# A change to a kernel

A Trainium2 kernel in raw Bass. Each change is traced through the code before it is run; then its result is given, and at the end why.

## The inputs

From the reference program:

~~~python
D_MODEL = 1024
BATCH = 1
SEQ = 256
DEPTH = 2
BLOCK_Q = 128
EPS = 1e-6
NEG = -1e30
D_FF = 2816
MLA_HEADS = 8
MLA_Q_RANK = 256
MLA_KV_RANK = 128
MLA_NOPE = 64
MLA_ROPE = 32
MLA_V = 64
ROPE_THETA = 10000.0
SWA_HEADS = 8
SWA_KV_HEADS = 2
SWA_HD = 64
SWA_WINDOW = 128
NSA_HEADS = 8
NSA_KV_HEADS = 2
NSA_HD = 64
NSA_CMP_LEN = 32
NSA_CMP_STRIDE = 16
NSA_CMP_HIDDEN = 128
NSA_SEL_LEN = 64
NSA_TOPK = 16
NSA_WINDOW = 512
NSA_FORCE = 1e4
DIFF_HEADS = 4
DIFF_HD = 64
N_BUCKETS = 32
MAX_DIST = 128
N_BIAS_HEADS = SWA_HEADS + NSA_HEADS + DIFF_HEADS
N_BRANCH = 4
BRANCH_W = 512
IN_COLS = sum(COL_SIZES)
N_MIXERS = 2
N_ATTN_LAYERS = (DEPTH + 1) // 2
N_RET_LAYERS = DEPTH // 2
NORM_EPS = 1e-6
N_NORMS = 6
DILATED_GROUPS = ((128, 1), (512, 4), (2048, 16))
N_GROUPS = len(DILATED_GROUPS)
H_A = 16
DH_A = 64
D_A = H_A * DH_A
ATTN_IN_COLS = N_GROUPS * 3 * D_A
BLK = 64
NEG_INF = -1e30
NUM_BUCKETS = 32
REL_MAX_DISTANCE = 1024
H_R = 4
DK_R = D_MODEL // H_R
D_V = H_R * DV_R
def setup_inputs(seed=0):
    out = dict(first_inputs(seed))
    for name, value in second_inputs(seed + 1).items():
        if name != "x":
            out[name + "_2"] = value
    return out
def setup_inputs(seed=0):
    import zlib
    import numpy as np
    out = dict(_drawn_inputs(seed))
    spreads = {}
    factors = {'mla_q_norm': 5.474, 'swa_sinks': 3.882}
    for name, (base, spread) in spreads.items():
        noise = np.random.default_rng([zlib.crc32(name.encode()), seed]).standard_normal(out[name].shape)
        drawn = base * np.exp(spread * noise) if base else spread * noise
        out[name] = jnp.asarray(drawn.astype(out[name].dtype))
    for name, factor in factors.items():
        out[name] = (out[name] * factor).astype(out[name].dtype)
    return out
~~~

## The kernel

This version passes the check below. Parts that the changes do not touch are left out, as marked.

~~~python
from contextlib import ExitStack
import math
import numpy as np
import concourse.bass as bass
from concourse import mybir
F32 = mybir.dt.float32
BF16 = mybir.dt.bfloat16
F32R = mybir.dt.float32r
ALU = mybir.AluOpType
ACT = mybir.ActivationFunctionType
AX_X = mybir.AxisListType.X
P = 128
# ... lines 13 to 126 left out
def build(nc, stream, x_rows, norm_gT_2, gains_2, table_2, pick_2, ret_const, decay, norm_gT, mla_gT, sinks, posT, lam, subln, table_1, consts, flip_dram, pick_1, out):
    ctx = ExitStack()
    with ctx:
        def sb(name, shape, dt=F32):
            return ctx.enter_context(nc.sbuf_tensor(name, shape, dt))
        def sem(name):
            return ctx.enter_context(nc.semaphore(name))
# ... lines 134 to 212 left out
        probs_sb = work_all[:, 0:768].rearrange("p (n c) -> p n c", n=2)
# ... lines 214 to 258 left out
        table_masked = sem("table_masked")
        vec_ready = sem("vec_ready")
        vec_copied = sem("vec_copied")
        vec_stored = sem("vec_stored")
        hankel_in = sem("hankel_in")
        bias_psum = sem("bias_psum")
        bias_ready = sem("bias_ready")
        filled = sem("filled")
        dve_chain = sem("dve_chain")
        h_in = sem("h_in")
        part_ready = sem("part_ready")
        h_ready = sem("h_ready")
        final_added = sem("final_added")
        h_squared = sem("h_squared")
        h_mean = sem("h_mean")
        r_ready = sem("r_ready")
        diag_ready = sem("diag_ready")
        row_psum = sem("row_psum")
        row_ready = sem("row_ready")
        perm_psum = sem("perm_psum")
        perm_ready = sem("perm_ready")
        y_squared = sem("y_squared")
        y_mean = sem("y_mean")
        ry_ready = sem("ry_ready")
        gu_scaled = sem("gu_scaled")
        down_hi = sem("down_hi")
        hi_back = sem("hi_back")
        lo_back = sem("lo_back")
        xT_ready = sem("xT_ready")
        uT_dve_ready = sem("uT_dve_ready")
        uT_act_ready = sem("uT_act_ready")
        gu_ready = sem("gu_ready")
        silu_ready = sem("silu_ready")
        prod_ready = sem("prod_ready")
        hid_hi_ready = sem("hid_hi_ready")
        hi_ready = sem("hi_ready")
        lo_ready = sem("lo_ready")
        hidden_ready = sem("hidden_ready")
        piece_ready = sem("piece_ready")
        piece_act_out = sem("piece_act_out")
        piece_dve_out = sem("piece_dve_out")
        mla_squares = sem("mla_squares")
        mla_mean = sem("mla_mean")
        mla_inv = sem("mla_inv")
        mla_normed = sem("mla_normed")
        mla_cT_psum = sem("mla_cT_psum")
        mla_cT = sem("mla_cT")
        mla_roped = sem("mla_roped")
        gains_in = sem("gains_in")
        params_2_in = sem("params_2_in")
        table_2_masked = sem("table_2_masked")
        vec_2_ready = sem("vec_2_ready")
        vec_2_copied = sem("vec_2_copied")
        vec_2_stored = sem("vec_2_stored")
        flip_2_in = sem("flip_2_in")
        hankel_2_in = [sem(f"hankel_2_in_{n}") for n in range(4)]
        head_scored = sem("head_scored")
        max_2_ready = sem("max_2_ready")
        scores_2 = sem("scores_2")
        exp_2_done = sem("exp_2_done")
        turned_2 = sem("turned_2")
        pT_2_ready = sem("pT_2_ready")
        out_2 = sem("out_2")
        stored_2 = sem("stored_2")
        ret_const_in = sem("ret_const_in")
        decay_exp = sem("decay_exp")
        decay_one_minus = sem("decay_one_minus")
        decay_ln = sem("decay_ln")
        decay_ready = sem("decay_ready")
        ret_rotated = sem("ret_rotated")
        ret_scores = sem("ret_scores")
        ret_exp = sem("ret_exp")
        ret_inner = sem("ret_inner")
        ret_y = sem("ret_y")
        ret_moments = sem("ret_moments")
        ret_inv = sem("ret_inv")
        ret_swish = sem("ret_swish")
        ret_head = sem("ret_head")
        gates_ready = sem("gates_ready")
        y_diff_ready = sem("y_diff_ready")
# ... lines 339 to 344 stand in the diff
        cmp_gelu = sem("cmp_gelu")
        cmp_kv = sem("cmp_kv")
        cmp_kv_out = sem("cmp_kv_out")
        cmp_spread = sem("cmp_spread")
        cmp_vB = sem("cmp_vB")
        cmp_scores = sem("cmp_scores")
        cmp_shifted = sem("cmp_shifted")
        cmp_exp = sem("cmp_exp")
        cmp_probs = sem("cmp_probs")
        cmp_pT_psum = sem("cmp_pT_psum")
        cmp_pT = sem("cmp_pT")
        lam_sums = sem("lam_sums")
        lam_exps = sem("lam_exps")
        scores_ready = sem("scores_ready")
        biased = sem("biased")
        negmax_ready = sem("negmax_ready")
        exp_done = sem("exp_done")
        probs_turned = sem("probs_turned")
        pT_ready = sem("pT_ready")
        attn_out = sem("attn_out")
        diff_sq = sem("diff_sq")
        diff_inv = sem("diff_inv")
        gb_ready = sem("gb_ready")
        gate_scaled = sem("gate_scaled")
        sig_ready = sem("sig_ready")
        merged = sem("merged")
        x_stored = sem("x_stored")
        block = ctx.enter_context(nc.Block())
        H_DMAS = 4
        PARAM_DMAS = 6
        def layer_slot(l):
            return l * C_LAYER
        def mix_slot(l):
            return l * C_LAYER + C_FFN
        C2 = DEPTH * C_LAYER
        MIX_2 = [C_DIL, C_RET]
        HEADS_2 = 16
        NU2 = HEADS_2 * TT
        def layer_slot_2(i):
            return C2 + i * (2 * C_FFN + C_DIL)
        PIECES_DIL = 2 * (N_T + TT * C_A + 8 + MLA_H)
        PIECES_RET = PIECES_DIL + 8 * 8 + 4
        RET_PIECES = ([("qk", t) for t in range(16)] + [("row", 0, n) for n in range(8)]
                      + [("row", 1, n) for n in range(8)]
                      + [("row", 2, n) for n in range(8)] + [("turn", 0, n) for n in range(2)]
                      + [("row", 3, n) for n in range(8)] + [("turn", 1, n) for n in range(2)]
                      + [("turn", 2, n) for n in range(2)] + [("turn", 3, n) for n in range(2)])
        def dilated_copy(g):
            n, bank = (g - PIECES_DIL) % 8, ps[:, 6 + g % 2, :]
            b = ((g - PIECES_DIL) // 8) % 2
            if n < 6:
                return qkD[:, b, n, :], bank[:, 0:SEQ], (HD ** -0.5 if n % 2 == 0 else 1.0)
            return vD[:, b, n - 6, :], bank[:, 0:A_COLS], n - 6
        def dilated_turn_copy(g):
            kp, bank = g - (PIECES_DIL + 64), ps[:, 6 + g % 2, :]
            return (mT_2[:, 2 * kp:2 * kp + 2, :].rearrange("p k (j r) -> p k r j", r=4),
                    bank.rearrange("p (k r j) -> p k r j", k=2, r=4), None)
        def retention_copy(g):
            what, bank = RET_PIECES[g - PIECES_RET], ps[:, 6 + g % 2, :]
            if what[0] == "qk":
                return qkT[:, what[1], :], bank[:, 0:SEQ], 1.0
            hh, n = what[1:]
            if what[0] == "turn":
                k = 4 * hh + 2 * n
                return yT_2[:, k:k + 2, :].rearrange("p k t -> p (k t)"), bank, None
            a, tt = n // 2, n % 2
            return (None, (hh, a, tt), bank)
        def retention_row_parts(hh, a, tt, bank):
            out, o = [], a * A_COLS
            while o < (a + 1) * A_COLS:
                end = min((a + 1) * A_COLS, 1024 if o < 1024 else 1536)
                src = bank[:, o - a * A_COLS:end - a * A_COLS]
                out.append((swish[hh % 2][:, tt, o:end] if o < 1024 else vH[hh % 2][:, tt, o - 1024:end - 1024], src))
                o = end
            return out
        def units():
            out = []
            for n in range(8):
                out.append(dict(kind="mla", k=QK_M, scale=QK_M ** -0.5, bias=20, head=n))
            for n in (0, 4, 1, 5, 2, 6, 3, 7):
                out.append(dict(kind="swa", k=HD, scale=HD ** -0.5, bias=n, head=n))
            for n in range(8):
                out.append(dict(kind="diff", k=HD, scale=HD ** -0.5, bias=16 + n // 2, head=n // 2, map=n % 2))
            for kind in ("sel", "win"):
                for n in (0, 4, 1, 5, 2, 6, 3, 7):
                    out.append(dict(kind=kind, k=HD, scale=HD ** -0.5, bias=8 + n, head=n))
            return out
        UNITS = units()
        NU = len(UNITS)
        PAIRS = NU // 2
        def jobs(t):
            return 1 if UNITS[2 * t]["kind"] == "diff" else 2
        JOBS_LAYER = sum(jobs(t) for t in range(PAIRS))
        def jobs_before(l, t):
            return l * JOBS_LAYER + sum(jobs(n) for n in range(t))
# ... lines 440 to 452 left out
        def pair_soft(l, t):
            return soft[:, (l * PAIRS + t) % 2, :, :, :]
# ... lines 455 to 602 left out
        def _(pe):
# ... lines 604 to 836 left out
            def turn(l, t):
# ... lines 838 to 849 left out
                for j in range(jobs(t - 1)):
                    n = jobs_before(l, t - 1) + j
                    pe.wait_ge(probs_normed, n + 1)
                    if l or t > 1:
                        pe.wait_ge(pT_ready, jobs_before(l, t - 1))
                    for b in range(3):
                        last = pe.transpose(ps[:, 2 + j, b * P:(b + 1) * P], probs_sb[:, j, b * P:(b + 1) * P], ident)
# ... lines 857 to 895 left out
            def attention(l):
                for t in range(STEPS):
                    if 1 <= t <= PAIRS:
                        turn(l, t)
                    if t < PAIRS:
# ... lines 901 to 910 left out
                    if 1 <= t <= PAIRS:
# ... lines 912 to 1176 left out
        def _(act):
            def take_high(c):
# ... lines 1179 to 1181 left out
                act.activation(split_part(c, high(c)), split_part(c, ring[:, c % NS, :]), ACT.Copy)\
                    .then_inc(hi_ready, 1)
            def take_high_back(c):
                act.wait_ge(ring_used, emptied_before(c))
                act.activation(high(c)[:, 2 * D:], ring[:, c % NS, 2 * D:], ACT.Copy).then_inc(hi_back, 1)
            def norm(p, gain, residues=False):
# ... lines 1188 to 1195 left out
                for k in range(KD):
                    act.wait_ge(xT_ready, 4 * p + k // 2 + 1)
                    dst, src = turned_places(uTh, k, turned_psum(p, k), residues)
                    act.activation(dst, src, ACT.Copy, scale=gain[:, k:k + 1]).then_inc(uT_act_ready, 1)
                square(1)
            def ffn(f, c0):
                def tile(g, i=None):
# ... lines 1203 to 1209 left out
                    act.activation(high(c)[:, 2 * D:3 * D], ring[:, c % NS, 2 * D:3 * D], ACT.Copy).then_inc(down_hi, 1)
# ... lines 1211 to 1213 left out
                    act.activation(hid_hi[:, g % 2, :], prod[:, g % 2, :], ACT.Copy).then_inc(hid_hi_ready, 1)
                    if c + 2 < N_SLOTS:
# ... lines 1216 to 1218 left out
                        act.activation(high(c)[:, 0:2 * D], ring[:, c % NS, 0:2 * D], ACT.Copy).then_inc(hi_ready, 1)
# ... lines 1220 to 1226 left out
            def square_outputs(q):
                for n in range(4):
                    act.wait_ge(part_ready, 4 * q + n + 1)
                    act.activation(ps[:, 4 + n, :], ps[:, n, :], ACT.Square, scale=D ** -0.5,
                                   accum_out=y_sq[:, n // 2, n % 2:n % 2 + 1]).then_inc(y_squared, 1)
            def copy_2(g, where):
# ... lines 1233 to 1236 left out
                if dst is None:
                    hh, a, tt = src
                    for dst, part in retention_row_parts(hh, a, tt, token):
                        last = act.activation(dst, part, ACT.Copy, scale=r_tok[:, tt:tt + 1])
                elif token is None:
                    last = act.activation(dst, src, ACT.Copy)
                else:
                    last = act.activation(dst, src, ACT.Copy, scale=r_tok[:, token:token + 1])
# ... lines 1245 to 1265 left out
            def retention(c0):
# ... lines 1267 to 1273 left out
                def decay(hh):
                    if hh:
                        act.wait_ge(ret_inner, hh)
                    for d in range(2):
                        last = act.activation(decays[:, d, :], rel[:, d, :], ACT.Exp,
                                              scale=lg[:, 4, 4 * d + hh:4 * d + hh + 1])
# ... lines 1280 to 1283 left out
                    s, v = piece_copied(PIECES_RET + RET_PIECES.index(("row", hh, 0)) + 6)
                    act.wait_ge(s, v)
                    act.activation(swish[hh % 2][:, :, :], swish[hh % 2][:, :, :], ACT.Silu).then_inc(ret_swish, 1)
                act.wait_ge(ret_const_in, 16)
                act.wait_ge(decay_ready, 1)
                copies(16)
                decay(0)
                copies(8)
                swishes(0)
                for hh in range(RH):
                    if hh:
                        act.wait_ge(ret_head, hh)
                    if hh + 1 < RH:
                        copies(8)
                        swishes(hh + 1)
                    if hh:
                        copies(2)
                    if hh + 1 < RH:
                        decay(hh + 1)
                copies(2)
            def copy_piece(l, what, n, place, scale=None):
                dst, src = place
                act.wait_ge(piece_ready, piece(l, what, n) + 1)
                if scale is None:
                    act.activation(dst, src, ACT.Copy).then_inc(piece_act_out, 1)
                else:
                    act.activation(dst, src, ACT.Copy, scale=scale).then_inc(piece_act_out, 1)
            def projections(l):
                c0 = mix_slot(l)
                def copy_rows(a):
                    for n in (2 * a, 2 * a + 1):
                        copy_piece(l, "row", n, row_place(n), r_tok[:, n % TT:n % TT + 1])
                copy_rows(0)
                act.wait_ge(*piece_copied(piece(l, "row", 1)))
                for tt in range(TT):
                    for j, (o, w) in enumerate(((0, 256), (256, 128))):
                        last = act.activation(xn[:, tt, o:o + w], row[:, tt, o:o + w], ACT.Square,
                                              accum_out=ssq[:, 2 * j + tt:2 * j + tt + 1])
                last.then_inc(mla_squares, 1)
                take_high(c0 + 2)
                copy_rows(1)
                take_high(c0 + 3)
                copy_rows(2)
                take_high(c0 + T_SLOTS[0])
                copy_rows(3)
                act.wait_ge(*piece_copied(piece(l, "row", 7)))
                act.activation(gates[:, :, :], row[:, :, ROW["gate"]:ROW["gate"] + 24], ACT.Tanh,
                               scale=0.5).then_inc(gates_ready, 1)
                if l == 0:
                    act.wait_ge(lam_sums, DEPTH)
                    for n in range(DEPTH):
                        last = act.activation(nlam[:, n, 0:2], nlam[:, n, 2:4], ACT.Exp)
                    last.then_inc(lam_exps, 1)
                take_high(c0 + T_SLOTS[1])
                take_high(c0 + T_SLOTS[2])
                take_high(c0 + T_SLOTS[3])
                for n in range(0, 8, 2):
                    copy_piece(l, "up", n, up_place(n))
                for n in range(0, 8, 2):
                    copy_piece(l, "head", n, head_place(n))
                take_high(c0 + T_SLOTS[4])
            def compress(l, t):
                if t == 1:
                    act.wait_ge(cmp_hidden, l + 1)
                    act.activation(hidC[:, 0, :], ps[:, 2, 0:2 * NC], ACT.Gelu_apprx_tanh)
                    act.activation(hidC[:, 1, :], ps[:, 3, 0:2 * NC], ACT.Gelu_apprx_tanh).then_inc(cmp_gelu, 1)
                elif t == 5:
                    act.wait_ge(cmp_shifted, l + 1)
                    act.activation(ce[:, :, :, :], cs[:, :, :, :], ACT.Exp).then_inc(cmp_exp, 1)
            def exps(l, t):
                if t or l:
                    act.wait_ge(probs_turned, jobs_before(l, t))
                s = pair_soft(l, t)
                for j, u in enumerate(UNITS[2 * t:2 * t + 2]):
                    a = l * NU + 2 * t + j
                    x, p = biased_sb[:, j, :], probs_sb[:, j, :]
                    act.wait_ge(negmax_ready, a + 1)
                    act.activation(p[:, 0:P], x[:, 0:P], ACT.Exp, bias=s[:, 1, j, 0:1], accum_out=s[:, 2, j, 0:1])
                    last = act.activation(p[:, P:3 * P], x[:, P:3 * P], ACT.Exp, bias=s[:, 1, j, 1:2],
                                          accum_out=s[:, 2, j, 1:2])
# ... lines 1364 to 1369 stand in the diff
                    if l or t:
                        act.wait_ge(attn_out, jobs_before(l, t))
                    act.activation(pT_sb[:, j, :], ps[:, 2 + j, 0:3 * P], ACT.Copy).then_inc(pT_ready, 1)
            def gate(l, m):
                g = gates_before(m)
                act.wait_ge(gate_scaled, 32 * l + g + 1)
                act.activation(gate_place(m), gate_in[:, g % 2, :], ACT.Tanh, scale=0.5).then_inc(sig_ready, 1)
            def copy_outputs(l, t):
                if branch_copy(t) is None:
                    return
                dst, src = branch_copy(t)
                act.wait_ge(attn_out, jobs_before(l, t + 1))
                act.activation(dst.rearrange("p f t -> p (f t)"), src, ACT.Copy).then_inc(branch_in, 1)
            def copy_diff(l):
                for fp in range(2):
                    act.wait_ge(diff_turned, 2 * l + fp + 1)
                    act.activation(yT[0][:, 2 * fp:2 * fp + 2, :].rearrange("p f t -> p (f t)"), ps[:, 2 + fp, :],
                                   ACT.Copy).then_inc(branch_in, 1)
            def attention(l):
                for t in range(STEPS):
                    if 1 <= t <= PAIRS:
                        copy_pT(l, t - 1)
                    if t and merge_at(2 * t - 1) is not None:
# ... lines 1393 to 1398 stand in the diff
                        take_high(mix_slot(l) + SPLIT_STEPS[t])
                    compress(l, t)
                    if merge_at(2 * t) is not None:
                        gate(l, merge_at(2 * t))
                    if t == 14:
                        copy_diff(l)
                gate(l, merge_at(2 * STEPS - 1))
            def decay_exponents():
                act.wait_ge(params_2_in, 16 * 3)
                act.activation(lg[:, 1, :], lg[:, 0, :], ACT.Exp).then_inc(decay_exp, 1)
                act.wait_ge(decay_one_minus, 1)
                act.activation(lg[:, 3, :], lg[:, 2, :], ACT.Ln).then_inc(decay_ln, 1)
            for c in range(2):
                take_high(c)
            for l in range(DEPTH):
                norm(3 * l + 0, norm_g[:, l, 0, :])
                ffn(2 * l, layer_slot(l))
                take_high_back(layer_slot(l) + C_FFN)
                norm(3 * l + 1, norm_g[:, l, 1, :])
                take_high_back(layer_slot(l) + C_FFN + 1)
                act.wait_ge(r_ready, 3 * l + 2)
                projections(l)
                attention(l)
                for j in range(2):
                    take_high(layer_slot(l + 1) - C_FFN + j)
                norm(3 * l + 2, norm_g[:, l, 2, :])
                ffn(2 * l + 1, layer_slot(l + 1) - C_FFN)
            for n in range(4):
                tt, cols = n // 2, slice(512 * (n % 2), 512 * (n % 2) + 512)
                act.wait_ge(final_added, n + 1)
                act.activation(xn[:, tt, cols], h[:, tt, cols], ACT.Square, scale=D ** -0.5,
                               accum_out=y_sq[:, tt, n % 2:n % 2 + 1]).then_inc(y_squared, 1)
            for i in range(DEPTH):
                norm(6 + 3 * i, norm_g2[:, i, 0, :])
                ffn(4 + 2 * i, layer_slot_2(i))
                take_high_back(layer_slot_2(i) + C_FFN)
                square_outputs(6 + 3 * i)
                norm(7 + 3 * i, norm_g2[:, i, 1, :], residues=i == 0)
                if i == 0:
                    dilated(layer_slot_2(i) + C_FFN)
                    decay_exponents()
                else:
                    act.wait_ge(r_ready, 7 + 3 * i + 1)
                    retention(layer_slot_2(i) + C_FFN)
                for j in range(2):
                    take_high(layer_slot_2(i) + C_FFN + MIX_2[i] + j)
                square_outputs(7 + 3 * i)
                norm(8 + 3 * i, norm_g2[:, i, 2, :])
                ffn(5 + 2 * i, layer_slot_2(i) + C_FFN + MIX_2[i])
                square_outputs(8 + 3 * i)
        @block.vector
        def _(dve):
            chain = [0]
            def link(ins):
                chain[0] += 1
                ins.then_inc(dve_chain, 1)
                dve.wait_ge(dve_chain, chain[0])
            def take_low(c):
                dve.wait_ge(hi_ready, SPLIT_INDEX[c] + 1)
                dve.tensor_tensor(split_part(c, ring_lo[:, c % NS, :]), split_part(c, ring[:, c % NS, :]),
                                  split_part(c, high(c).bitcast(F32)), ALU.subtract).then_inc(lo_ready, 1)
            def take_low_back(c):
                dve.wait_ge(hi_back, BACK_SLOTS.index(c) + 1)
                dve.tensor_tensor(ring_lo[:, c % NS, 2 * D:], ring[:, c % NS, 2 * D:],
                                  high(c)[:, 2 * D:].bitcast(F32), ALU.subtract).then_inc(lo_back, 1)
            def norm(p, gain, residues=False, backs=()):
                for k in range(KD):
                    dve.wait_ge(uT_act_ready, KD * p + (k // 2) * 2 + 2)
                    dst, src = turned_places(uTl, k, turned_psum(p, k), residues)
                    hi = uTh[:, k, :].bitcast(F32)
                    if residues:
                        hi = hi.rearrange("p (r j) -> p j r", r=4)
                    dve.scalar_tensor_tensor(dst, src, gain[:, k:k + 1], hi, ALU.mult,
                                             ALU.subtract).then_inc(uT_dve_ready, 1)
                for c in backs[:1]:
                    take_low_back(c)
                dve.wait_ge(h_squared, 2 * (p + 1))
                dve.tensor_scalar(h_sq[:, :], h_sq[:, :], 1.0 / D, EPS, ALU.mult, ALU.add).then_inc(h_mean, 1)
                dve.wait_ge(r_ready, p + 1)
                for tt in range(TT):
# ... lines 1479 to 1704 left out
            def projections(l):
# ... lines 1706 to 1757 left out
                dve.engine_nop().then_inc(mla_roped, 1)
# ... lines 1759 to 1774 left out
                                  ap=[parts, [1, CMP_LEN], [SEQ, 2], [CMP_STRIDE, NC]])
                dve.tensor_tensor(blk, windows, pos[:, l, :].rearrange("p (l a b) -> p l a b", a=1, b=1)
                                  .to_broadcast([P, CMP_LEN, 2, NC]), ALU.add).then_inc(blocks_ready, 1)
            def compress(l, t):
                r = 8 * NC
                cs16 = cs.rearrange("p t h c -> p (t h) c")
                ce16 = ce.rearrange("p t h c -> p (t h) c")
                if t == 2:
                    dve.wait_ge(cmp_kv, l + 1)
                    dve.tensor_copy(cmps[:, 0:2 * NC], ps[:, 2, 64:64 + 2 * NC])
                    dve.tensor_copy(vc[0:NC, :], ps[0:NC, 2, 128:256]).then_inc(cmp_kv_out, 1)
                elif t == 3:
                    dve.wait_ge(cmp_spread, l + 1)
                    spread = ps[0:r, 2, 256:384].rearrange("p (k g d) -> p k g d", k=2, g=1).to_broadcast([r, 2, 4, HD])
                    own = head_of_row.rearrange("p (k g d) -> p k g d", k=2, d=1).to_broadcast([r, 2, 4, HD])
                    dve.tensor_tensor(vB[0:r, :, :, :].rearrange("p g k d -> p k g d"), spread, own,
                                      ALU.mult).then_inc(cmp_vB, 1)
                elif t == 4:
                    dve.wait_ge(cmp_scores, l + 1)
                    for kv in range(2):
                        for tt in range(TT):
                            last = dve.scalar_tensor_tensor(
                                cs[:, tt, 4 * kv:4 * kv + 4, :],
                                ps[:, 2 + kv, tt * 4 * NC:(tt + 1) * 4 * NC].rearrange("p (h c) -> p h c", h=4),
                                HD ** -0.5, cmp_neg[:, tt:tt + 1, :].to_broadcast([P, 4, NC]), ALU.mult, ALU.add)
                    link(last)
                    link(dve.tensor_reduce(cden[:, 0, :], cs16, AX_X, ALU.max))
                    dve.tensor_tensor(cs16, cs16, cden[:, 0, :].unsqueeze(2).to_broadcast([P, 16, NC]),
                                      ALU.subtract).then_inc(cmp_shifted, 1)
                elif t == 6:
                    dve.wait_ge(cmp_exp, l + 1)
                    for tt in range(TT):
                        last = dve.tensor_tensor(ce[:, tt, :, :], ce[:, tt, :, :],
                                                 cmp_ok[:, tt:tt + 1, :].to_broadcast([P, 8, NC]), ALU.mult)
                    link(last)
                    link(dve.tensor_reduce(cden[:, 1, :], ce16, AX_X, ALU.add))
                    link(dve.scalar_tensor_tensor(cden[:, 0, :], cden[:, 1, :], 0.0, cden[:, 1, :], ALU.is_equal, ALU.add))
                    link(dve.reciprocal(cden[:, 2, :], cden[:, 0, :]))
                    link(dve.tensor_tensor(cden[:, 1, :].rearrange("p (t h) -> p t h", t=TT),
                                           cden[:, 2, :].rearrange("p (t h) -> p t h", t=TT),
                                           gates[:, :, 0:24:3], ALU.mult))
                    dve.tensor_tensor(ce16, ce16, cden[:, 1, :].unsqueeze(2).to_broadcast([P, 16, NC]),
                                      ALU.mult).then_inc(cmp_probs, 1)
                elif t == 7:
                    dve.wait_ge(cmp_pT_psum, l + 1)
                    dve.tensor_copy(pcT[0:r, :], ps[0:r, 2, 0:SEQ]).then_inc(cmp_pT, 1)
            def bias_max(l, t):
                soft_ = pair_soft(l, t)
                for j, u in enumerate(UNITS[2 * t:2 * t + 2]):
                    a, b = l * NU + 2 * t + j, u["bias"]
                    dve.wait_ge(scores_ready, a + 1)
                    if a >= 2:
                        dve.wait_ge(exp_done, a - 1)
                    x, s = biased_sb[:, j, :], soft_[:, :, j, :]
                    dve.tensor_tensor_reduce(x[:, 0:P], ps[:, j, 0:P], bias[:, b, P:SEQ], u["scale"], NEG, ALU.add, ALU.max,
                                             accum_out=s[:, 0, 0:1])
                    dve.tensor_tensor_reduce(x[:, P:3 * P], ps[:, j, P:3 * P], bias[:, b, :], u["scale"], NEG, ALU.add,
                                             ALU.max, accum_out=s[:, 0, 1:2]).then_inc(biased, 1)
                    dve.wait_ge(biased, a + 1)
                    floor = sink[:, l, u["head"]:u["head"] + 1] if u["kind"] == "swa" else NEG
                    dve.tensor_scalar(s[:, 1, :], s[:, 0, :], floor, -1.0, ALU.max, ALU.mult).then_inc(negmax_ready, 1)
            def normalise(l, t):
                u, s = UNITS[2 * t], pair_soft(l, t)
                den, c = s[:, 2, :, :], s[:, 0, :, :]
                dve.wait_ge(exp_done, l * NU + 2 * t + 2)
                if u["kind"] == "swa":
                    link(dve.tensor_tensor(den, den, s[:, 3, :, :], ALU.add))
                link(dve.reciprocal(c, den))
                if u["kind"] in ("sel", "win"):
                    o = 3 * u["head"] + (1 if u["kind"] == "sel" else 2)
                    link(dve.tensor_tensor(c, c, gates[:, :, o:o + 13:12].rearrange("p t h -> p h t"), ALU.mult))
                elif u["kind"] == "diff":
                    link(dve.tensor_scalar(c[:, 1, :], c[:, 1, :], nlam[:, l, 2:3], None, ALU.mult))
                    x, y = probs_sb[:, 0, :], probs_sb[:, 1, :]
                    parts = (slice(0, P), slice(P, 3 * P))
                    for tt in range(TT):
                        last = dve.tensor_scalar(y[:, parts[tt]], y[:, parts[tt]], c[:, 1, tt:tt + 1], None, ALU.mult)
                    link(last)
                    for tt in range(TT):
                        last = dve.scalar_tensor_tensor(x[:, parts[tt]], x[:, parts[tt]], c[:, 0, tt:tt + 1],
# ... lines 1855 to 1864 stand in the diff
                if part == 0:
                    dve.wait_ge(attn_out, jobs_before(l, 12))
                    link(dve.tensor_copy(yR[:, 3, :, :], ps[:, 4:4 + TT, :]))
                    dve.engine_nop().then_inc(diff_taken, 1)
                else:
                    link(dve.tensor_tensor(sq, y, y, ALU.mult))
                    link(dve.tensor_reduce(ssq[:, 0:8], sq, AX_X, ALU.add))
                    dve.tensor_scalar(ssq[:, 0:8], ssq[:, 0:8], 1.0 / P, EPS, ALU.mult, ALU.add).then_inc(diff_sq, 1)
                    dve.wait_ge(diff_inv, l + 1)
                    link(dve.tensor_tensor(y, y, rsq[:, 0:8].unsqueeze(2).to_broadcast([P, 8, P]), ALU.mult))
                    dve.scalar_tensor_tensor(y, y, 1.0 - lam_init(l), sub[:, l:l + 1, :].to_broadcast([P, 8, P]),
                                             ALU.mult, ALU.mult).then_inc(y_diff_ready, 1)
            def scale_gate(l, m):
                g = gates_before(m)
                dve.wait_ge(gb_ready, N_MERGE * l + m + 1)
                if 32 * l + g >= 2:
                    dve.wait_ge(sig_ready, 32 * l + g - 1)
                dve.tensor_tensor(gate_in[:, g % 2, :], ps[:, 7 - m % 2, 0:SEQ], r_row[:, :],
                                  ALU.mult).then_inc(gate_scaled, 1)
            def add_branch(l, m):
                b, ct, gate, _, _, _ = merge_parts(m)
                n = 32 * l + branches_before(m)
                if gate:
                    dve.wait_ge(sig_ready, 32 * l + gates_before(m) + 1)
                else:
                    dve.wait_ge(gb_ready, N_MERGE * l + m + 1)
                    dve.wait_ge(sig_ready, 32 * (l + 1))
                x = ps[:, 7 - m % 2, SEQ:2 * SEQ]
                if b == 0:
                    dve.scalar_tensor_tensor(mT[:, ct, :], gate_place(m), 1.0, x, ALU.add, ALU.mult).then_inc(merged, 1)
                else:
                    link(dve.scalar_tensor_tensor(gated[m % 2], gate_place(m), 1.0, x, ALU.add, ALU.mult))
                    dve.wait_ge(merged, n)
                    dve.tensor_tensor(mT[:, ct, :], mT[:, ct, :], gated[m % 2], ALU.add).then_inc(merged, 1)
            def attention(l):
                def empty(i):
                    if tile_at(i) is not None:
                        copy_tile(l, tile_at(i))
                    else:
                        scale_gate(l, merge_at(i))
                def add(i):
                    if merge_at(i) is not None and merge_parts(merge_at(i))[3]:
                        add_branch(l, merge_at(i))
                for t in range(STEPS):
                    if t:
                        empty(2 * t - 1)
                    if t == 13:
                        diff_norm(l, 0)
                    if t < PAIRS:
                        bias_max(l, t)
                    if t:
                        add(2 * t - 1)
                    if t < PAIRS:
                        normalise(l, t)
                    if t == 13:
                        diff_norm(l, 1)
                    if t in SPLIT_STEPS:
                        take_low(mix_slot(l) + SPLIT_STEPS[t])
                    empty(2 * t)
                    compress(l, t)
                    add(2 * t)
                empty(2 * STEPS - 1)
                for m in range(32, N_MERGE):
                    add_branch(l, m)
            def decay_rates():
                dve.wait_ge(decay_exp, 1)
                link(dve.tensor_scalar(lg[:, 2, :], lg[:, 1, :], -1.0, 1.0, ALU.mult, ALU.add))
                dve.tensor_scalar(lg[:, 4, :], lg[:, 2, :], -1.0, 1.0, ALU.mult, ALU.add).then_inc(decay_one_minus, 1)
                dve.wait_ge(decay_one_minus, 1)
                link(dve.tensor_scalar(lg[:, 0, :], lg[:, 4, :], 1e-30, None, ALU.max))
                link(dve.reciprocal(lg[:, 4, :], lg[:, 0, :]))
                link(dve.tensor_tensor(lg[:, 0, :], lg[:, 4, :], lg[:, 1, :], ALU.mult))
                dve.wait_ge(decay_ln, 1)
                dve.tensor_tensor(lg[:, 4, :], lg[:, 0, :], lg[:, 3, :], ALU.mult).then_inc(decay_ready, 1)
            dve.memset(zero_bf[:, :], 0.0).then_inc(filled, 1)
            dve.memset(half_neg[:, :], -0.5).then_inc(filled, 1)
            dve.memset(ones[:, :], 1.0).then_inc(filled, 1)
            dve.memset(table_sb[:, 20:21][0:32], 0.0)
            dve.memset(qkT[32:33, 4, 0:21], NEG).then_inc(table_masked, 1)
            dve.wait_ge(vec_ready, 1)
# ... lines 1945 to 2213 left out
~~~

## The check

Each version is built for the chip and then run in the instruction-level simulator with its race detector on. The run must end, and the outputs must be finite and agree with the reference within bounds. A version can fail by a data race, a semaphore race, a deadlock, NaN or inf, wrong values, a read of memory that it has not written, or a refusal by the build. The simulator fills memory that was never written with NaN and refuses most reads of bytes that still belong to an earlier tile.

## Change 1, to the kernel above

~~~diff
--- before.py
+++ after.py
@@ -339,6 +339,7 @@
         diff_taken = sem("diff_taken")
         diff_turned = sem("diff_turned")
         probs_normed = sem("probs_normed")
+        factors_ready = sem("factors_ready")
         branch_in = sem("branch_in")
         blocks_ready = sem("blocks_ready")
         cmp_hidden = sem("cmp_hidden")
@@ -1364,6 +1365,15 @@
                     if u["kind"] == "swa":
                         last = act.activation(s[:, 3, j, :], s[:, 1, j, :], ACT.Exp, bias=sink[:, l, u["head"]:u["head"] + 1])
                     last.then_inc(exp_done, 1)
+            def normalise(l, t):
+                if jobs(t) == 1:
+                    return
+                act.wait_ge(factors_ready, l * PAIRS + t + 1)
+                c = pair_soft(l, t)[:, 0, :, :]
+                for j in range(2):
+                    p = probs_sb[:, j, :]
+                    act.activation(p[:, 0:P], p[:, 0:P], ACT.Copy, scale=c[:, j, 0:1])
+                    act.activation(p[:, P:3 * P], p[:, P:3 * P], ACT.Copy, scale=c[:, j, 1:2]).then_inc(probs_normed, 1)
             def copy_pT(l, t):
                 for j in range(jobs(t)):
                     act.wait_ge(probs_turned, jobs_before(l, t) + j + 1)
@@ -1393,6 +1403,7 @@
                         gate(l, merge_at(2 * t - 1))
                     if t < PAIRS:
                         exps(l, t)
+                        normalise(l, t)
                     if t >= 2:
                         copy_outputs(l, t - 2)
                     if t in SPLIT_STEPS:
@@ -1855,10 +1866,7 @@
                                                         y[:, parts[tt]], ALU.mult, ALU.add)
                     last.then_inc(probs_normed, 1)
                     return
-                for j in range(2):
-                    p = probs_sb[:, j, :]
-                    dve.tensor_scalar(p[:, 0:P], p[:, 0:P], c[:, j, 0:1], None, ALU.mult)
-                    dve.tensor_scalar(p[:, P:3 * P], p[:, P:3 * P], c[:, j, 1:2], None, ALU.mult).then_inc(probs_normed, 1)
+                dve.engine_nop().then_inc(factors_ready, 1)
             def diff_norm(l, part):
                 y = yR[:, 3, :, :].rearrange("p t (h d) -> p (t h) d", h=4)
                 sq = out_tmp.rearrange("p t (h d) -> p (t h) d", h=4)
~~~

### Trace

1. The hunks, in order.
- Semaphore list: adds `factors_ready`.
- Scalar queue: adds `normalise(l, t)`. It returns for one-job pairs. Otherwise it waits on `factors_ready` for `l * PAIRS + t + 1`, scales `probs_sb[:, j, :]` in place by `c[:, j, 0:1]` and `c[:, j, 1:2]`, and increments `probs_normed` once per j.
- Scalar `attention`: calls it directly after `exps(l, t)`.
- Vector `normalise`: drops the four `tensor_scalar` scalings and their `probs_normed` increments, and adds `dve.engine_nop().then_inc(factors_ready, 1)`.

2. Operands. `ACT.Copy` with a `[P, 1]` scale already appears in `norm` (`scale=gain[:, k:k + 1]`). `probs_sb`, a view of `work_all`, is written by the Scalar engine in `exps`, and `soft` is read and written by it there. Nothing illegal shows here.

3. Is c finished when the Scalar engine reads it? The Vector queue runs `link(dve.reciprocal(c, den))`, and for sel/win also `link(dve.tensor_tensor(c, c, gates...))`. Each `link` waits for `dve_chain` before going on, so the `engine_nop` issues after c has been written. Its increment carries the completion of c.

4. Are the exponentials in `probs_sb` complete before the in-place scaling on the same queue? Vector `normalise` first waits `exp_done >= l * NU + 2 * t + 2`, both units of the pair, and only then reaches the nop. Scalar therefore gets its own completion back through `factors_ready`.

5. Can c be overwritten while Scalar still reads it? `pair_soft` alternates two slots, so the next writer is `bias_max(l, t + 2)`. It waits `exp_done >= a - 1`, which is the exponential of pair t + 1, unit j. Those exponentials wait `probs_turned >= jobs_before(l, t + 1)`, and the PE turns pair t only after waiting `probs_normed`, incremented by the second scaling of each j. ScalarE is strict FIFO, so the first scaling precedes the second. The slot is protected.

6. `probs_normed` now has two incrementing engines. At the handover from pair 7 (swa, Scalar) to pair 8 (diff, Vector), Vector's increment follows `exp_done >= 18`. Exponentials of pair 8 follow `probs_turned >= 16`, which follows `probs_normed >= 16`. The two sources cannot mix at that point.

7. Count of `factors_ready`. `units()` gives 8 mla, 8 swa, 8 diff, 8 sel and 8 win, so NU = 40 and PAIRS = 20. Pairs 0..3 are mla, 4..7 swa, 8..11 diff, 12..15 sel, 16..19 win. In layer 0:
- t = 0: Vector raises it to 1, Scalar waits for 1.
- t = 7: raised to 8, wait for 8.
- t = 8..11: Vector takes the `elif u["kind"] == "diff"` branch, which ends in `last.then_inc(probs_normed, 1)` and `return`. The nop stands after that return, so nothing is added and the value stays 8. Scalar returns at `jobs(t) == 1` without waiting.
- t = 12: Vector reaches the nop and raises it to 9. Scalar waits for `0 * 20 + 12 + 1` = 13.

8. Could later Vector work supply the missing four? Vector `normalise(0, 13)` waits `exp_done >= 28`. The exponentials of pair 13 sit on the Scalar queue behind the blocked wait for 13, so `exp_done` stays at 26. Vector cannot pass pair 13, and `factors_ready` stays at 9.

9. Does the PE offer another way out? `turn(0, 13)` handles pair 12: `jobs_before(0, 12)` = 16 + 4 = 20, so it waits `probs_normed >= 21`. That increment belongs to the Scalar scalings behind the blocked wait. PE stops too. The printed code has no other increment of `factors_ready`; it is new in this diff.

10. Are there earlier cycles at t < 12? Scalar's gate for 2t-1 stands before `exps`, and Vector's `empty(2 * t - 1)` before `bias_max`; Vector `add(2 * t - 1)` needs only that gate. Then Vector `normalise` needs `exps`, and Scalar `normalise` needs the factors. The order is consistent, so the first twelve steps run.

11. Later users of `work_all` after attention may have relied on the scaling being on the Vector queue. Those lines are left out, and layer 0 never reaches them.

12. Weighing: the mismatch between a wait counted over all pairs and an increment made only on non-diff pairs holds on every schedule. It strikes at layer 0, pair 12, with 9 reached against 13 wanted. No race was found before that point in the printed lines. The expected failure is a deadlock.

Verdict before the run: it deadlocks (chance of passing: 2 in 100).

### Result

The version deadlocked.

~~~text
DeadlockException: Deadlock detected!
simulate(): machine quiescent with 17 timeline(s) still parked — deadlock:
  core 0 I-12649: parked on SemWait { wait: SyncWait { sync_type: semaphore, id: 193, ant_name: Some("factors_ready"), wait_mode: sem_ge_imm, wait_value: Some(13), wait_reg: None }, receive_overhead_ns: 8 }
  core 0 I-15542: parked on SemWait { wait: SyncWait { sync_type: semaphore, id: 142, ant_name: Some("hi_ready"), wait_mode: sem_ge_imm, wait_value: Some(41), wait_reg: None }, receive_overhead_ns: 7 }
  core 0 I-18699: parked on SemWait { wait: SyncWait { sync_type: semaphore, id: 217, ant_name: Some("diff_sq"), wait_mode: sem_ge_imm, wait_value: Some(1), wait_reg: None }, receive_overhead_ns: 35 }
[cut]
~~~

## Trying a fix

Step 7 found it: the wait on `factors_ready` parked at 13 is Scalar's for layer 0, pair 12, where Vector gives only 9. The count must cover two-job pairs alone. Correcting the wait adds no instruction to the diff branch. The message is cut after three waits.

~~~diff
--- before.py
+++ after.py
@@ -1369,5 +1369,5 @@
                 if jobs(t) == 1:
                     return
-                act.wait_ge(factors_ready, l * PAIRS + t + 1)
+                act.wait_ge(factors_ready, jobs_before(l, t) - (l * PAIRS + t) + 1)
                 c = pair_soft(l, t)[:, 0, :, :]
                 for j in range(2):
~~~

Each pair has one or two jobs, so jobs minus pairs counts the two-job pairs already passed: pair 12 of layer 0 waits for 20 - 12 + 1 = 9, and layer 1 starts at 36 - 20 + 1 = 17. Both match Vector's increments. The remaining risk is a left-out user of `work_all` or a wait in steps 13 to 20 that the deadlock hid; the printed chains through `probs_turned` make that small. Chance of passing: 88 in 100.

The patched version passed the check.

The passing run bears out the count: the wait now equals the increments made, 9 at pair 12 and 17 at layer 1's first pair. It was not run on a chip. The patch cures the fault and gives up nothing: the scaling stays on Scalar, with no order added. Raising `factors_ready` in the diff branch, before its `return`, would close the gap instead, provided that change 1's wait is kept as it was (not run).

## Why change 1 failed

The rule comes from the code: a `wait_ge` passes only once the semaphore has reached the value it names, so none of the increments which that takes may depend on work that stands behind the wait. Before the change the scalings stood on the Vector queue behind `link(...)`, so no count of pairs had to be kept between engines; `probs_normed` was counted in jobs. A chip would hang too (not run), since no other printed line increments `factors_ready`.

The trace in hindsight. The forecast was right, by the true cause. Step 7 decided it, and steps 8 and 9 closed the ways out on Vector and PE; these three hold.

Step 11 left the later users of `work_all` open because their lines are left out. The failing run does not reach them, but the patched version, which keeps the scaling on Scalar, passes the simulator. Step 10 leaned partly on left-out pieces of the gate schedule, and its `add` can also wait on `merged`, which in the printed lines only Vector raises; the stop at the wait for pair 12 shows that the earlier steps did run.

To carry over. When a change adds a semaphore whose increment is skipped on some loop trips, by an early return or otherwise, count the increments actually made before the first wait that follows the skipped trips, and compare that with the wait's formula, in each layer.
